# A change to a kernel

A Trainium2 kernel in raw Bass. Each change is traced through the code before it is run; then its result is given, and at the end why.

## The inputs

From the reference program:

~~~python
D_MODEL = 1024
BATCH = 1
SEQ = 1024
DEPTH = 1
DEC_BATCH = 8
DEC_SEQ = 4
PAST_LEN = 4096
PAGE_SIZE = 128
D_MIX = D_MODEL
HG_WIDTH = D_MIX // 2
HG_HEADS = 4
HG_DK = HG_WIDTH // HG_HEADS
HG_DV = HG_DK
HG_CHUNK = 64
NSA_WIDTH = D_MIX - HG_WIDTH
NSA_HEADS = 8
NSA_DK = NSA_WIDTH // NSA_HEADS
NSA_KV_HEADS = 2
NSA_GROUP = NSA_HEADS // NSA_KV_HEADS
CMP_STRIDE = 16
CMP_BLOCK = 32
CMP_PARTS = CMP_BLOCK // CMP_STRIDE
CMP_HIDDEN = 4 * NSA_DK
SLC_BLOCK = 64
SLC_TOPK = 16
WINDOW = 512
WIN_QBLOCK = 128
SLC_QBLOCK = 16
N_KV_SLOTS = 4
D_FF = 2816
CONV_W = 3
EPS = 1e-6
COL_KV = N_KV_SLOTS * NSA_KV_HEADS * NSA_DK
COL_WIN = 2 * NSA_KV_HEADS * NSA_DK
COL_GATE = 3 * NSA_HEADS
SPLITS = (HG_WIDTH, HG_WIDTH, HG_WIDTH, HG_WIDTH, NSA_WIDTH, COL_KV, COL_WIN, COL_GATE)
D_IN = 4 * HG_WIDTH + NSA_WIDTH + COL_KV + COL_WIN + COL_GATE
kernel_name = "hgrn2_nsa_convffn_hybrid_step"
_drawn_inputs = setup_inputs
def setup_inputs(seed: int = 0) -> dict:
    key = jax.random.key(seed)
    ks = jax.random.split(key, 24)
    f32 = jnp.float32
    nrm = lambda k, shape, scale=1.0: scale * jax.random.normal(k, shape, f32)
    n_pages = PAST_LEN // PAGE_SIZE
    n_used = DEC_BATCH * n_pages
    n_pool = n_used + n_used // 4
    win_len = min(WINDOW, PAST_LEN)
    page_table = jax.random.permutation(ks[3], n_pool)[:n_used].reshape(DEC_BATCH, n_pages).astype(jnp.int32)
    return {
        "x_prompt": nrm(ks[0], (BATCH, SEQ, D_MODEL)),
        "x_sample": nrm(ks[1], (DEC_BATCH, DEC_SEQ, D_MODEL)),
        "cache_nsa_kv": nrm(ks[2], (DEPTH, n_pool, PAGE_SIZE, N_KV_SLOTS, NSA_KV_HEADS, NSA_DK)),
        "cache_win_kv": nrm(ks[4], (DEPTH, DEC_BATCH, win_len, 2, NSA_KV_HEADS, NSA_DK)),
        "state_hgrn": nrm(ks[5], (DEPTH, DEC_BATCH, HG_HEADS, HG_DK, HG_DV), 0.3),
        "state_ffn_conv": nrm(ks[6], (DEPTH, DEC_BATCH, CONV_W - 1, D_FF)),
        "page_table": page_table,
        "norm1": 1.0 + nrm(ks[7], (DEPTH, D_MODEL), 0.05),
        "w_in": nrm(ks[8], (DEPTH, D_MODEL, D_IN), D_MODEL ** -0.5),
        "hg_lb_logits": nrm(ks[9], (DEPTH + 1, HG_WIDTH)),
        "hg_norm": 1.0 + nrm(ks[10], (DEPTH, HG_WIDTH), 0.05),
        "cmp_pe": nrm(ks[11], (DEPTH, 2, CMP_PARTS, CMP_STRIDE, NSA_DK), 0.5),
        "cmp_w1": nrm(ks[12], (DEPTH, 2, CMP_PARTS, CMP_STRIDE, NSA_DK, CMP_HIDDEN), (CMP_BLOCK * NSA_DK) ** -0.5),
        "cmp_w2": nrm(ks[13], (DEPTH, 2, CMP_HIDDEN, NSA_DK), CMP_HIDDEN ** -0.5),
        "w_out": nrm(ks[14], (DEPTH, D_MIX, D_MODEL), D_MIX ** -0.5),
        "norm2": 1.0 + nrm(ks[15], (DEPTH, D_MODEL), 0.05),
        "w_gate": nrm(ks[16], (DEPTH, D_MODEL, D_FF), D_MODEL ** -0.5),
        "w_val": nrm(ks[17], (DEPTH, D_MODEL, D_FF), D_MODEL ** -0.5),
        "conv_w": nrm(ks[18], (DEPTH, CONV_W, D_FF), CONV_W ** -0.5),
        "conv_b": nrm(ks[19], (DEPTH, D_FF), 0.02),
        "w_down": nrm(ks[20], (DEPTH, D_FF, D_MODEL), D_FF ** -0.5),
        "norm_f": 1.0 + nrm(ks[21], (D_MODEL,), 0.05),
    }
def setup_inputs(seed=0):
    import zlib
    import numpy as np
    out = dict(_drawn_inputs(seed))
    spreads = {}
    factors = {'conv_b': 5.743}
    for name, (base, spread) in spreads.items():
        noise = np.random.default_rng([zlib.crc32(name.encode()), seed]).standard_normal(out[name].shape)
        drawn = base * np.exp(spread * noise) if base else spread * noise
        out[name] = jnp.asarray(drawn.astype(out[name].dtype))
    for name, factor in factors.items():
        out[name] = (out[name] * factor).astype(out[name].dtype)
    return out
~~~

## The kernel

This version passes the check below. Parts that the changes do not touch are left out, as marked.

~~~python
from contextlib import ExitStack
import concourse.bass as bass
from concourse import mybir
F32 = mybir.dt.float32
F32R = mybir.dt.float32r
I32 = mybir.dt.int32
U32 = mybir.dt.uint32
ALU = mybir.AluOpType
ACT = mybir.ActivationFunctionType
AX = mybir.AxisListType
P = 128
D = 1024
KD = D // P
T = 1024
DB, DS = 8, 4
# ... lines 16 to 40 left out
    def __init__(self, eng, sem, base=0):
        self.eng, self.sem, self.base, self.n = eng, sem, base, 0
# ... lines 43 to 52 left out
    at = np.arange(P + DT)
# ... lines 54 to 74 left out
def project_in(nc, io, keep, scratch, consts_sb):
# ... lines 76 to 94 left out
    nth = [on_act[:n + 1].count(on_act[n]) for n in range(len(units))]
    after_fm = lambda j: len(FM) + j
    block_weights = [("tm", 5, 1), ("tm", 5, 3), ("tm", 5, 5), ("tm", 5, 7), ("tm", 6, 1), ("tm", 6, 3)]
    with ExitStack() as ctx:
        sb = lambda name, shape, dt=F32: ctx.enter_context(nc.sbuf_tensor(name, shape, dt))
        sem = lambda name: counted(ctx.enter_context(nc.semaphore(name)), consts_sb["used"][1])
        with ExitStack() as place:
# ... lines 102 to 136 left out
        w_in_s = consts_sb["soft"]["p1_w_in0"]
# ... lines 138 to 141 left out
        cached = consts_sb["soft"]["p1_cached"]
# ... lines 143 to 221 left out
        x_in3 = [consts_sb["soft"][f"p3_x_in{i}"] for i in range(2)]
        @block.gpsimd
        def _(pool):
            for j, (c, w) in enumerate(GROUPS):
# ... lines 226 to 235 left out
                if j == after_fm(5):
                    pool.wait_ge(hq_out, 16 * 3 * HH)
                    for k in range(2):
                        for q in range(2):
                            pool.dma_start(keep["w1"][:, :, k, q], io["cmp_w1"][0, k, q].rearrange("(s u) d h -> (u d) s h", u=2)
                                           ).then_inc(consts_sb["soft"]["p3_w1_in"], 16)
# ... lines 242 to 244 left out
        def _(act):
# ... lines 246 to 288 left out
            def block_weights_high(s):
                if s == 0:
                    act.wait_ge(consts_sb["soft"]["p3_w1_in"], 64)
# ... lines 292 to 438 left out
def prompt_attention(nc, io, keep, scratch, consts_sb):
# ... lines 440 to 490 left out
    with ExitStack() as ctx:
        sb = lambda name, shape, dt=F32: ctx.enter_context(nc.sbuf_tensor("a4_" + name, shape, dt))
        sem = lambda name: ctx.enter_context(nc.semaphore("p4_" + name))
        vv, kk, qs = keep["vv"], keep["kk"], keep["qs"]
        KT = [keep["KTa"], sb("KTb", [P, 2, 2, T], F32R)]
        Q = [keep["Qa"], sb("Qb", [P, R, T], F32R)]
# ... lines 497 to 519 left out
        t_ready, h_ready, l_ready, pv_ready = (sem(n) for n in ("t_ready", "h_ready", "l_ready", "pv_ready"))
# ... lines 521 to 537 left out
        def _(sp):
            for h in range(R):
# ... lines 540 to 542 left out
                if h == 1:
                    for b in range(DB // 2):
                        for g in range(NG):
                            tok = T + DS * (DB // 2 + b)
                            dst = scratch["o_mix"][tok:tok + DS, HGW + 256 * g:HGW + 256 * g + 256]
                            sp.dma_start(dst.rearrange("t (r d) -> t r d", d=DK), keep["ob"][32 * b + 16 * g:32 * b + 16 * g + 16, 1, :]
                                         ).then_inc(consts_sb["soft"]["p7_o_out"], 16)
            sp.wait_ge(consts_sb["soft"]["p7_o_out"], 256)
            sp.wait_ge(kT_ready, 4)
            sp.wait_ge(vL_ready, 2)
            for k in range(4):
                sp.dma_start(keep["w5a"][:, k], io["w_out"][0, k * P:(k + 1) * P, :]).then_inc(consts_sb["soft"]["p5_w_in0"], 16)
            for a in range(NG * NQ):
# ... lines 556 to 559 left out
                if a == NQ:
                    sp.wait_ge(s_ready, units[NU // 2].fill0)
                    for k in range(4):
                        sp.dma_start(keep["w5b"][:, k], io["w_out"][0, (4 + k) * P:(5 + k) * P, :]).then_inc(consts_sb["soft"]["p5_w_in1"], 16)
                if a == NQ + 4:
                    sp.wait_ge(qL_ready, R)
                    for t in range(2):
                        sp.wait_ge(oT_out[t], 16 * (NQ // 2 + 1))
                        rows = slice(t * P, t * P + P)
                        done = consts_sb["soft"][f"p5_front_in{t}"]
# ... lines 570 to 593 left out
        def _(act):
# ... lines 595 to 620 left out
            def high_of(u, k):
# ... lines 622 to 624 left out
                if u.pair and k == u.groups - 1:
                    if u.qt + u.g > 0:
                        act.wait_ge(pv_ready, pv_before[u.n - 2 if u.qt else u.n - 3])
                    nc.scalar.copy(PcH[:], src).then_inc(h_ready, 1)
                else:
                    if G >= 3:
                        act.wait_ge(pv_ready, pv_of_group[G - 3])
                    nc.scalar.copy(PTH[:, G % 3, :], src).then_inc(h_ready, 1)
            def upper_half(u):
                a = u.g * NQ + u.qt
                act.wait_ge(pv_ready, pv_before[u.n])
# ... lines 636 to 748 left out
        def _(pe):
# ... lines 750 to 800 left out
            def values(u, k):
# ... lines 802 to 818 left out
                last.then_inc(pv_ready, 1)
                if done and not u.pair:
                    nc.tensor.matmul(out, VC[:, 1, u.g, :], PcH[:], start=False, stop=False)
                    nc.tensor.matmul(out, VC[:, 1, u.g, :], PcL[:], start=False, stop=True).then_inc(pv_ready, 1)
# ... lines 823 to 843 left out
def project_out(nc, io, keep, scratch, consts_sb):
    ident, hf = consts_sb["ident"], keep["hf"]
    with ExitStack() as ctx:
        sb = lambda name, shape: ctx.enter_context(nc.sbuf_tensor("a5_" + name, shape, F32))
        sem = lambda name: ctx.enter_context(nc.semaphore("p5_" + name))
# ... lines 849 to 857 left out
        py = [ctx.enter_context(nc.psum_tensor(f"py{i}", [P, 512], F32)) for i in range(4)]
        th = [ctx.enter_context(nc.psum_tensor(f"th{i}", [P, 4, P], F32)) for i in range(2)]
        soft = consts_sb["soft"]
        w_in = [soft["p5_w_in0"], soft["p5_w_in1"]]
        wH_ready, wL_ready, oL_ready = sem("wH_ready"), sem("wL_ready"), sem("oL_ready")
        g2_in, x1_out = sem("g2_in"), [soft["p5_x1_out0"], soft["p5_x1_out1"]]
# ... lines 864 to 882 left out
        def arrived(eng, t):
            if t < FRONT:
                eng.wait_ge(soft[f"p5_front_in{t}"], 48)
# ... lines 886 to 888 left out
        def _(sp):
# ... lines 890 to 907 left out
            sp.dma_start(keep["raw"][:], io["w_gate"][0].rearrange("(k p) n -> p k n", p=P)[:, :, 0:2 * P]).then_inc(soft["p6_wu_in0"], 16)
# ... lines 909 to 938 left out
        def _(act):
# ... lines 940 to 957 left out
            for t in range(NT):
# ... lines 959 to 983 left out
                if t == 8:
                    act.wait_ge(y_ready, 2 * NT)
                    act.wait_ge(soft["p6_wu_in0"], 16)
# ... lines 987 to 1117 left out
def feed_forward(nc, io, keep, scratch, consts_sb):
# ... lines 1119 to 1172 left out
    with ExitStack() as ctx:
        sb = lambda name, shape, dt=F32: ctx.enter_context(nc.sbuf_tensor("a6_" + name, shape, dt))
        sem = lambda name: ctx.enter_context(nc.semaphore("p6_" + name))
# ... lines 1176 to 1178 left out
        with ExitStack() as views:
# ... lines 1180 to 1182 left out
            with ExitStack() as same:
# ... lines 1184 to 1190 left out
        S = sb("S", [P, 2, 4, P])
# ... lines 1192 to 1211 left out
        soft = consts_sb["soft"]
        wu_in = [soft[f"p6_wu_in{a}"] for a in range(2)]
        wd_in = [soft[f"p6_wd_in{i}"] for i in range(RING)]
        front_ready = [sem(f"front_in{j}") for j in range(NGR)]
        a_in = [None, soft["p6_a_in1"], soft["p6_a_in2"]]
# ... lines 1217 to 1740 left out
            for i in range(PIECES):
                n, g = i // NGR, i % NGR
                p, c = n // NQ, n % NQ
                pe.wait_ge(wdL_ready, i + 1)
                if c == 0:
                    pe.wait_ge(aL_ready, NGR * p + g + 1)
                if i == 0:
                    pe.wait_ge(kept, kept_at[LAST - 1, M4, 1])
                if i == NGR:
                    pe.wait_ge(added, len(by_dve))
                if g == 0 and n >= 2:
                    pe.wait_ge(yT_kept, n - 1)
                for o in range(2):
                    for j in range(2):
                        f = 2 * g + j
                        high, low = aH[p][:, f], aL[p][:, f]
                        for part, (w, a) in enumerate(((wdH, high), (wdH, low), (wdL, high))):
                            last = nc.tensor.matmul(acc(n, o), wd_slot(w, i)[:, j, P * o:P * o + P], a, start=(f + part == 0),
                                                    stop=(f == NF - 1 and part == 2))
                last.then_inc(w_used if g < NGR - 1 else d_ready, 1)
                if n >= 1 and g == 1:
                    turn_rows(n - 1)
                if n == 1 and g < 6:
                    turn_tails(g)
            turn_rows(UNITS - 1)
def forget(dve, used):
    nums = sorted(used)
    runs = [n for i, n in enumerate(nums) if i == 0 or nums[i - 1] != n - 1]
    ends = [n for i, n in enumerate(nums) if i + 1 == len(nums) or nums[i + 1] != n + 1]
    for a, b in zip(runs, ends):
        dve.sem_clear(range(a, b + 1))
def select(nc, io, keep, scratch, consts_sb):
    ident = consts_sb["ident"]
    z = scratch["z_tok"]
    NS = 8
    SEL = PAST
    NB = DB // 2
    ROWTOK = 16
    with ExitStack() as ctx:
        sb = lambda name, shape, dt=F32: ctx.enter_context(nc.sbuf_tensor("a5_" + name, shape, dt))
        sem = lambda name: counted(ctx.enter_context(nc.semaphore("p7_" + name)), consts_sb["used"][7])
        SX = [keep["room0"], keep["room1"]]
# ... lines 1783 to 1789 stand in the diff
        sb("kvc_room", [P, DB, 512])
        kvc = keep["kvc"]
        Kw = sb("Kw", [P, DB, 4, 256])
        PwT = sb("PwT", [P, 4, P])
        PnT = sb("PnT", [DS, 2, P])
        vn = sb("vn", [DS, DB, 2, P])
        new_tok, qblk, gates = keep["new_tok"], keep["qblk"], keep["gates_s"]
        knT = sb("knT", [P, 2, DT])
        wmask = sb("wmask", [P, 2 * DS])
        nmask = sb("nmask", [P, DS])
        gmask = sb("gmask", [P, 24])
        rowtok = sb("rowtok", [DT, 2, P])
        rowsum = sb("rowsum", [32, P])
        overlap = sb("overlap", [P, 2, 64])
        gprod = sb("gprod", [P, 2, 24])
        coef = sb("coef", [P, 2, 3, NG])
        Pc = sb("Pc", [P, 256])
        PcT = sb("PcT", [P, 2, 2, P])
        PcS = sb("PcS", [P, 2, 32])
        imp = sb("imp", [32, 62])
        top = sb("top", [32, 8])
        sel = sb("sel", [32, 64])
        c0 = sb("c0", [P, 64])
        sb("behind_c0", [P, 2, 64])
        bm = keep["bm"]
        bmm = sb("bmm", [P, 64])
        col = sb("col", [P, 2, 16])
        den = sb("den", [P, 2, 4])
        warm = sb("warm", [P, 1])
        ob = keep["ob"]
        vv, kk, KT, Q, V2, qs = keep["vv"], keep["kk"], keep["KTa"], keep["Qa"], keep["V2a"], keep["qs"]
        KCH, KCL, VC = keep["KCH"], keep["KCL"], keep["VC"]
        mask_in4, cmask_in4 = sb("mask_in4", [P, 2, P]), PwT[:].rearrange("p c (t n) -> p (c t) n", n=NCP)
        KwT.append(sb("KwT2", [P, 2, 512]))
        kcT_p, vc_p = keep["kcT_p"], keep["vc_p"]
        NBK = NCP - 1
        NQ = T // P
        tr = [ctx.enter_context(nc.psum_tensor(f"r_tr{i}", [P, 512], F32)) for i in range(2)]
        sw = [ctx.enter_context(nc.psum_tensor(f"r_sw{i}", [P, 512], F32)) for i in range(2)]
        sc = [ctx.enter_context(nc.psum_tensor(f"r_sc{i}", [P, 512], F32)) for i in range(2)]
        misc = ctx.enter_context(nc.psum_tensor("r_misc", [P, 512], F32))
        po = ctx.enter_context(nc.psum_tensor("r_po", [P, 512], F32))
        vn_in, rmask_in = sem("vn_in"), sem("rmask_in")
        front_in, blocks_front = consts_sb["soft"]["p7_front_in"], consts_sb["soft"]["p7_blocks_in"]
# ... lines 1834 to 1840 stand in the diff
        w_step, w_max, w_exp, pw_turned, pw_kept = (sem(n) for n in ("w_step", "w_max", "w_exp", "pw_turned", "pw_kept"))
        c_step, c_max, c_exp, c_done, pc_turned, pc_step, pc_kept, imp_ready, k_step, sel_ready, exp_ready = (sem(n) for n in (
            "c_step", "c_max", "c_exp", "c_done", "pc_turned", "pc_step", "pc_kept", "imp_ready", "k_step", "sel_ready", "exp_ready"))
        m_step, m_ready, x_ready, e_ready, pt_turned, pn_turned, pn_kept, pv_ready, side_ready, o_step, o_ready = (sem(n) for n in (
            "m_step", "m_ready", "x_ready", "e_ready", "pt_turned", "pn_turned", "pn_kept", "pv_ready", "side_ready", "o_step", "o_ready"))
        o_out = consts_sb["soft"]["p7_o_out"]
        pt_kept = [sem("pt_kept_dve"), sem("pt_kept_act")]
        kc_clear, kcH_ready, kc_ready = (sem(n) for n in ("kc_clear", "kcH_ready", "kc_ready"))
        mask_in, four_in = consts_sb["soft"]["p7_mask_in"], consts_sb["soft"]["p7_four_in"]
        a_kv_in, a_q_in = sem("a_kv_in"), [sem(f"a_q_in{h}") for h in range(R)]
        kT_ready, kH_ready, kL_ready, vH_ready, qH_ready = (sem("a_" + n) for n in (
            "kT_ready", "kH_ready", "kL_ready", "vH_ready", "qH_ready"))
        q_raw = lambda h: qs[h][0:DK, :] if h < 2 else Kw[0:DK, h - 2].rearrange("p c x -> p (c x)")
        block = ctx.enter_context(nc.Block())
        @block.gpsimd
        def _(pool):
            for dst, src in ((overlap, "c_overlap"), (rowsum, "c_rowsum"), (rowtok, "c_rowtok"), (gmask, "c_gmask")):
                pool.dma_start(dst[:], io[src]).then_inc(mask_in, 16)
            pool.dma_start(mask_in4[:, 0, :], io["c_causal"]).then_inc(four_in, 16)
            pool.dma_start(mask_in4[:, 1, :], io["c_older"]).then_inc(four_in, 16)
            pool.dma_start(cmask_in4, io["c_cmask"]).then_inc(four_in, 16)
        @block.sync
        def _(sp):
            sp.dma_start(nmask[:], io["c_rnmask"]).then_inc(rmask_in, 16)
            sp.dma_start(wmask[:], io["c_rwmask"]).then_inc(rmask_in, 16)
            def blocks_in(G):
                sp.dma_start(kvc[:, NB * G:NB * G + NB, :], scratch["kvc"][NB * G:NB * G + NB].rearrange("b p x -> p b x")).then_inc(kv_in[G], 16)
            def window_in(G):
# ... lines 1869 to 1877 stand in the diff
                    for g in range(NG):
                        tok = T + DS * (NB * G + b)
                        dst = scratch["o_mix"][tok:tok + DS, HGW + 256 * g:HGW + 256 * g + 256]
                        sp.dma_start(dst.rearrange("t (r d) -> t r d", d=DK), ob[32 * b + 16 * g:32 * b + 16 * g + 16, G, :]).then_inc(o_out, 16)
            def keys_in():
                for a in range(2):
                    sp.dma_start(kk[:, a].rearrange("p t g x -> p t (g x)"),
                                 z[0:T, 1280 + 256 * a:1408 + 256 * a].rearrange("(t p) x -> p t x", p=P)).then_inc(a_kv_in, 16)
                for a in range(2):
                    c = 1408 + 256 * a
                    sp.dma_start(vv[:, a], z[0:T, c:c + P].rearrange("(t p) x -> p t x", p=P)).then_inc(a_kv_in, 16)
            def queries_in(h):
                sp.dma_start(q_raw(h), scratch["q_T"][:, h, 0:T]).then_inc(a_q_in[h], 16)
            window_in(0)
# ... lines 1892 to 1909 stand in the diff
        def _(act):
            act.wait_ge(rs_step, 1)
            nc.scalar.activation(rs[:], rs[:], ACT.Sqrt).then_inc(rs_root, 1)
            act.wait_ge(front_in, 48)
            nc.scalar.activation(gates[:], gates[:], ACT.Sigmoid).then_inc(sig_ready, 1)
            nc.scalar.activation(keep["gates"][:], keep["gates_p"][:], ACT.Sigmoid)
            nc.scalar.activation(warm[:], ident[:, 0:1], ACT.Exp)
            def window_keys(G):
                for i in range(NB * G, NB * G + NB):
                    act.wait_ge(kw_turned, i + 1)
                    if i >= NB:
                        act.wait_ge(sw_ready, G)
                    nc.scalar.copy(KwT[i % NB // 2][:, i % 2, :], tr[i % 2][:]).then_inc(kw_kept, 1)
            def block_exps(G):
                act.wait_ge(c_max, G + 1)
                if G >= 1:
                    act.wait_ge(pc_turned, G)
                nc.scalar.activation(Pc[:, 0:NCD - 1], sc[G][:, 0:NCD - 1], ACT.Exp, bias=col[:, G, 0:1], scale=SCALE,
                                     accum_out=col[:, G, 1:2]).then_inc(c_exp, 1)
            def window_exps(G):
                act.wait_ge(w_max, G + 1)
                nc.scalar.activation(Sw[:, G, :], Sw[:, G, :], ACT.Exp, bias=col[:, G, 2:3], scale=SCALE,
                                     accum_out=col[:, G, 3:4]).then_inc(w_exp, 1)
            def probabilities(G):
                act.wait_ge(m_ready, G + 1)
                for i in range(4):
                    act.wait_ge(x_ready, 4 * G + i + 1)
                    n = SEL // 4 + (DS if i == 3 else 0)
                    piece = SX[G][:, SEL // 4 * i:SEL // 4 * i + n]
                    nc.scalar.activation(piece, piece, ACT.Exp, bias=col[:, G, 4:5], scale=SCALE, accum_out=den[:, G, i:i + 1]).then_inc(e_ready, 1)
            def turned(G):
                for i in range(1, 8, 2):
                    act.wait_ge(pt_turned, 8 * G + i + 1)
                    if G == 1 and i == 1:
                        act.wait_ge(pv_ready, NB)
                    nc.scalar.copy(PT[:, 4 * i:4 * i + 4, :].rearrange("p j r -> p (j r)"), tr[i % 2][:]).then_inc(pt_kept[1], 1)
            def compressed_high():
                act.wait_ge(kc_clear, 1)
                nc.scalar.copy(KCH[0:64, :, 0:NBK], kcT_p[:])
                nc.scalar.copy(KCH[64:128, :, 0:NBK], kcT_p[:])
                nc.scalar.copy(VC[0:NBK, 0, :, 0:DK], vc_p[:])
                nc.scalar.copy(VC[64:64 + NBK, 1, :, 0:DK], vc_p[:]).then_inc(kcH_ready, 1)
            def keys_high(e):
                act.wait_ge(kT_ready, e + 1)
                nc.scalar.mul(KT[:, 0, e // 2, 512 * (e % 2):512 * (e % 2) + 512], tr[e % 2][:], SCALE).then_inc(kH_ready, 1)
# ... lines 1955 to 1961 stand in the diff
            block_exps(0)
            window_keys(0)
            probabilities(0)
            turned(0)
            window_exps(0)
            block_exps(1)
            probabilities(1)
            turned(1)
            for e in range(4):
                keys_high(e)
            for a in range(2):
                values_high(a)
            window_keys(1)
            window_exps(1)
            for h in range(R):
                queries_high(h)
        @block.vector
        def _(dve):
            forget(dve, consts_sb["used"][3])
            nc.vector.tensor_scalar(rs[:], rs[:], 1.0 / P, EPS, ALU.mult, ALU.add).then_inc(rs_step, 1)
            nc.vector.memset(sel[:], 1.0)
            nc.vector.memset(Pc[:, NCD - 1:NCD], 0.0)
            ws, cs, ms, ks, pcs, os = (Steps(dve, s) for s in (w_step, c_step, m_step, k_step, pc_step, o_step))
            hj = lambda x: x.rearrange("p (sa hj c) -> p sa hj c", hj=64, c=4)
            def blocks_maximum(G):
                dve.wait_ge(sc_ready, G + 1)
                nc.vector.tensor_tensor(SX[G][:, SEL:], sc[G][:, 256:256 + DS], nmask[:], ALU.add)
                ws(nc.vector.tensor_tensor(Sw[:, G, WIN:], sc[G][:, 260:260 + DS], wmask[:, DS:], ALU.add))
                cs(nc.vector.tensor_reduce(col[:, G, 0:1], sc[G][:, 0:NCD - 1], AX.X, ALU.max, negate=True))
                nc.vector.tensor_scalar(col[:, G, 0:1], col[:, G, 0:1], SCALE, None, ALU.mult).then_inc(c_max, 1)
            def window_maximum(G):
                dve.wait_ge(sw_ready, G + 1)
                nc.vector.tensor_copy(Sw[:, G, DS:WIN], sw[G][:, DS:])
                ws(nc.vector.tensor_tensor(Sw[:, G, 0:DS], sw[G][:, 0:DS], wmask[:, 0:DS], ALU.add))
                ws(nc.vector.tensor_reduce(col[:, G, 2:3], Sw[:, G, :], AX.X, ALU.max, negate=True))
                nc.vector.tensor_scalar(col[:, G, 2:3], col[:, G, 2:3], SCALE, None, ALU.mult).then_inc(w_max, 1)
            def normalize(G):
                dve.wait_ge(c_exp, G + 1)
                cs(nc.vector.reciprocal(col[:, G, 1:2], col[:, G, 1:2]))
                nc.vector.tensor_scalar(Pc[:, 0:NCD - 1], Pc[:, 0:NCD - 1], col[:, G, 1:2], None, ALU.mult).then_inc(c_done, 1)
            def fold(G):
                dve.wait_ge(pc_turned, G + 1)
# ... lines 2004 to 2031 left out
            def turned(G):
                for i in range(0, 8, 2):
                    dve.wait_ge(pt_turned, 8 * G + i + 1)
                    if G == 1 and i == 0:
                        dve.wait_ge(pv_ready, NB)
                    nc.vector.tensor_copy(PT[:, 4 * i:4 * i + 4, :].rearrange("p j r -> p (j r)"), tr[i % 2][:]).then_inc(pt_kept[0], 1)
# ... lines 2038 to 2047 left out
            def combine(G):
                dve.wait_ge(pv_ready, NB * (G + 1))
                dve.wait_ge(side_ready, G + 1)
                out = ob[:, G, :]
                for n, (k, x, c) in enumerate(((1, po, 0), (0, sc[G], 0), (2, sc[G], P))):
# ... lines 2053 to 2084 left out
            nc.vector.tensor_copy(knT[:].rearrange("p a t -> p (a t)"), po[:, 384:448]).then_inc(kn_kept, 1)
# ... lines 2086 to 2099 left out
            gs(nc.vector.tensor_tensor(gprod[:], po[:, 448:496].rearrange("p (a x) -> p a x", a=2), gmask[:].unsqueeze(1).to_broadcast([P, 2, 24]), ALU.mult))
# ... lines 2101 to 2124 left out
        def _(pe):
            def window(G):
                pe.wait_ge(kw_in[G], 16 * NB)
                for b in range(NB * G, NB * G + NB):
                    if b >= NB * G + 2:
# ... lines 2130 to 2133 left out
            def window_score(G):
                pe.wait_ge(kw_kept, NB * G + NB)
                for b in range(NB * G, NB * G + NB):
                    r = 32 * (b % NB)
                    last = nc.tensor.matmul(sw[G][r:r + 32, :], qblk[:, b, :], KwT[b % NB // 2][:, b % 2, :], start=True, stop=True)
                last.then_inc(sw_ready, 1)
            def small_scores(G):
# ... lines 2141 to 2144 left out
                for b in range(NB * G, NB * G + NB):
                    r = 32 * (b % NB)
                    nc.tensor.matmul(sc[G][r:r + 32, 0:256], qblk[:, b, :], kvc[:, b, 0:256], start=True, stop=True)
                for a in range(2):
                    for b in range(NB * G, NB * G + NB):
                        r = 32 * (b % NB)
                        last = nc.tensor.matmul(sc[G][r:r + 32, 256 + DS * a:260 + DS * a], qblk[:, b, :], knT[:, a, DS * b:DS * b + DS], start=True, stop=True)
                last.then_inc(sc_ready, 1)
            def choose(G):
                pe.wait_ge(c_done, G + 1)
                for t in range(2):
                    last = nc.tensor.transpose(misc[:, P * t:P * t + P], Pc[:, P * t:P * t + P], ident[:])
                last.then_inc(pc_turned, 1)
            def importance(G):
                pe.wait_ge(pc_kept, G + 1)
                for t in range(2):
                    last = nc.tensor.matmul(misc[0:32, 256:320], PcS[:, t, :], overlap[:, t, :], start=(t == 0), stop=(t == 1))
                last.then_inc(imp_ready, 1)
            def expand(G):
                pe.wait_ge(sel_ready, G + 1)
                nc.tensor.matmul(misc[:, 320:384], rowsum[:], sel[:], start=True, stop=True).then_inc(exp_ready, 1)
            def window_turn(G):
                pe.wait_ge(w_exp, G + 1)
                for c in range(4):
                    nc.tensor.transpose(sw[G][:, c * P:(c + 1) * P], Sw[:, G, c * P:(c + 1) * P], ident[:])
                nc.tensor.transpose(sc[G][0:DS, 384:512], Sw[:, G, WIN:], ident[:]).then_inc(pw_turned, 1)
            def turn(G):
                for i in range(8):
                    pe.wait_ge(e_ready, 4 * G + i // 2 + 1)
                    if i >= 2:
                        pe.wait_ge(pt_kept[i % 2], 4 * G + i // 2)
                    else:
                        pe.wait_ge(kw_kept, NB)
                    for j in range(4):
                        last = nc.tensor.transpose(tr[i % 2][:, P * j:P * j + P], SX[G][:, P * (4 * i + j):P * (4 * i + j) + P], ident[:])
                    last.then_inc(pt_turned, 1)
                nc.tensor.transpose(sc[G][0:DS, 256:384], SX[G][:, SEL:], ident[:]).then_inc(pn_turned, 1)
            def ready(G):
                pe.wait_ge(pt_kept[0], 4 * G + 4)
                pe.wait_ge(pt_kept[1], 4 * G + 4)
                pe.wait_ge(pn_kept, G + 1)
                if G == 0:
                    pe.wait_ge(vn_in, 32)
                else:
# ... lines 2189 to 2201 stand in the diff
                        last = nc.tensor.matmul(po[r, 0:P], PnT[:, 0, r], vn[:, NB * G + b, 0, :], start=False, stop=True)
                last.then_inc(pv_ready, 1)
            def side_values(G):
                pe.wait_ge(pw_kept, G + 1)
                rows = [(b, slice(32 * (b % NB), 32 * (b % NB) + 32)) for b in range(NB * G, NB * G + NB)]
                for t in range(2):
                    for b, r in rows:
                        nc.tensor.matmul(sc[G][r, 0:P], PcT[:, G, t, r], kvc[:, b, 256 + P * t:256 + P * t + P], start=(t == 0), stop=(t == 1))
                for c in range(4):
                    for b, r in rows:
                        nc.tensor.matmul(sc[G][r, P:2 * P], PwT[:, c, r], Kw[:, b, c, P:2 * P], start=(c == 0), stop=False)
                for b, r in rows:
                    last = nc.tensor.matmul(sc[G][r, P:2 * P], PnT[:, 1, r], vn[:, b, 1, :], start=False, stop=True)
                last.then_inc(side_ready, 1)
            def turn_keys(e):
                if e == 0:
                    pe.wait_ge(a_kv_in, 64)
                elif e >= 2:
                    pe.wait_ge(kL_ready, e - 1)
                for b in range(4):
                    for d in range(2):
                        last = nc.tensor.matmul(tr[e % 2][DK * d:DK * d + DK, b * P:(b + 1) * P], kk[:, e // 2, 4 * (e % 2) + b, 0, :], ident[:], start=True, stop=True)
                last.then_inc(kT_ready, 1)
            pe.wait_ge(front_in, 48)
            for a in range(2):
                last = nc.tensor.transpose(po[:, 384 + DT * a:384 + DT * a + DT], new_tok[:, 256 * a:256 * a + P], ident[0:DT, 0:DT])
            last.then_inc(kn_ready, 1)
            pe.wait_ge(kn_kept, 1)
            small_scores(0)
            choose(0)
            pe.wait_ge(mask_in, 64)
            importance(0)
            expand(0)
            pe.wait_ge(sig_ready, 1)
            for G in range(2):
                last = nc.tensor.matmul(po[:, 448 + 24 * G:472 + 24 * G], rowtok[:, G, :], gates[:], start=True, stop=True)
            last.then_inc(g_ready, 1)
            window(0)
            window_score(0)
            turn(0)
            pe.wait_ge(g_kept, 1)
            ready(0)
            values(0, 0)
# ... lines 2245 to 2268 left out
def compress_and_scan(nc, io, keep, scratch, consts_sb):
# ... lines 2270 to 2272 left out
    NS = 8
# ... lines 2274 to 2279 left out
    with ExitStack() as ctx:
        sb = lambda name, shape, dt=F32: ctx.enter_context(nc.sbuf_tensor("a3_" + name, shape, dt))
        sem = lambda name: counted(ctx.enter_context(nc.semaphore("p3_" + name)), consts_sb["used"][3])
# ... lines 2283 to 2316 left out
        S = sb("S", [P, 2, P])
# ... lines 2318 to 2328 left out
        x_in = [consts_sb["soft"][f"p3_x_in{i}"] for i in range(3)]
# ... lines 2330 to 2342 left out
        sx_in0, sx_in1 = (consts_sb["soft"][f"p7_sx_in{i}"] for i in range(2))
# ... lines 2344 to 2364 left out
        LAST = NS * NU
        PAIRS = NS * DB
# ... lines 2367 to 2446 left out
        def _(sp):
# ... lines 2448 to 2470 left out
            def values(j):
                u, i = j // 4, j % 4
                sp.wait_ge(x_in[j % 3], 32 * (j // 3 + 1))
                sp.dma_start(scratch["v_s"][u // 4, i, :, u % 4], X[j % 3][:, :, :, 384:512]).then_inc(v_out[j % 3], 16)
# ... lines 2475 to 2481 left out
            def first_scores():
# ... lines 2483 to 2488 left out
                for b in range(DB // 2):
                    sp.dma_start(keep["room0"][32 * b:32 * b + 32, 0:PAST].rearrange("r (s x) -> r s x", s=NS),
                                 scratch["s_x"][b].rearrange("s r x -> r s x")).then_inc(sx_in0, 16)
            def second_scores():
# ... lines 2493 to 2498 left out
                for b in range(DB // 2):
                    sp.dma_start(keep["room1"][32 * b:32 * b + 32, 0:PAST].rearrange("r (s x) -> r s x", s=NS),
                                 scratch["s_x"][DB // 2 + b].rearrange("s r x -> r s x")).then_inc(sx_in1, 16)
            def third_values():
# ... lines 2503 to 2505 left out
                sp.dma_start(keep["room2"][:], scratch["v_s"][0, 2]).then_inc(consts_sb["soft"]["p7_v_in2"], 16)
            def first_values(c):
                sp.wait_ge(mm_ready, (2 * (PAIRS + 6), 2 * LAST)[c])
                sp.dma_start(keep["V7"][c][:], scratch["v_s"][0, c]).then_inc(consts_sb["soft"][f"p7_v_in{c}"], 16)
            def first_blocks():
# ... lines 2511 to 2513 left out
                sp.dma_start(keep["kvc"][:, 0:DB // 2], scratch["kvc"][0:DB // 2].rearrange("b p x -> p b x")
                             ).then_inc(consts_sb["soft"]["p7_blocks_in"], 16)
# ... lines 2516 to 2531 left out
            for dst, src in ((keep["new_tok"][:], z[T:TOK, 1280:1792]), (keep["gates_s"][:], z[T:TOK, 1792:1816]),
                             (keep["gates_p"][:], z[0:T, 1792:1816].rearrange("(t p) n -> p t n", p=P))):
                sp.dma_start(dst, src).then_inc(consts_sb["soft"]["p7_front_in"], 16)
# ... lines 2535 to 2537 left out
            for at in range(LAST):
                u, s = at // NS, at % NS
                if at == NS:
# ... lines 2541 to 2586 left out
        def _(act):
# ... lines 2588 to 2605 left out
            def hidden(u, k):
                act.wait_ge(mm_ready, 2 * (NS * u + NS - 1) + k + 1)
# ... lines 2608 to 2629 left out
            def high_parts(at, k):
                u, s = at // NS, at % NS
# ... lines 2632 to 2646 left out
            act.wait_ge(consts_sb["soft"]["p3_w1_in"], 64)
            for s in range(SPLIT, NS):
# ... lines 2649 to 2652 left out
            for at in range(LAST):
                u, s = at // NS, at % NS
# ... lines 2655 to 2658 left out
                for k in range(2):
                    if at + 1 < LAST:
                        high_parts(at + 1, k)
                    if s == NS - 1:
# ... lines 2663 to 2671 left out
        def _(dve):
# ... lines 2673 to 2737 left out
            def low_parts(at, k):
                u, s = at // NS, at % NS
# ... lines 2740 to 2754 left out
            def queries(u):
                if u >= 2:
                    dve.wait_ge(s_ready, NS * (u - 1))
# ... lines 2758 to 2764 left out
            for s in range(SPLIT, NS):
# ... lines 2766 to 2791 left out
            for at in range(LAST):
                u, s = at // NS, at % NS
# ... lines 2794 to 2829 left out
        def _(pe):
            def turn(at, kind):
                u, s = at // NS, at % NS
# ... lines 2833 to 2848 left out
            def project(at, k):
                u, s = at // NS, at % NS
# ... lines 2851 to 2854 left out
                for m in range(2 if u < DB else 1):
                    out = ph[2 * k + m][:].rearrange("p (g n) -> p g n", g=NG)
                    for q in range(2):
                        for part, (w, x) in enumerate(((w1H, XTH), (w1L, XTH), (w1H, XTL))):
                            flags = {"start": s + q + part == 0, "stop": s == NS - 1 and q == 1 and part == 2}
# ... lines 2860 to 2869 left out
            def score(at):
                u, s = at // NS, at % NS
# ... lines 2872 to 2908 left out
            def bias_rows():
                for s in range(NS):
                    if s >= SPLIT:
                        pe.wait_ge(w1L_ready, s - SPLIT + 1)
                    for k, row in enumerate((hg, st)):
                        for q in range(2):
                            for part, w in enumerate((w1H, w1L)):
                                last = nc.tensor.matmul(row[0:2, 0:256], pe2[:, 16 * k + 8 * q + s, :], w[:, s, k, q, :],
                                                        start=(q + s + part == 0), stop=(q == 1 and s == NS - 1 and part == 1))
# ... lines 2918 to 2986 left out
            for at in range(LAST):
                u, s = at // NS, at % NS
# ... lines 2989 to 3023 left out
def hybrid_step(nc, io):
    with ExitStack() as ctx:
        sb = lambda name, shape: ctx.enter_context(nc.sbuf_tensor(name, shape, F32))
        scratch = {
            "z_tok": nc.dram_tensor("z_tok", [TOK, 1816], F32).ap(),
            "q_T": nc.dram_tensor("q_T", [64, NH, TOK], F32).ap(),
            "x1": nc.dram_tensor("x1", [TOK, D], F32).ap(),
            "o_T": nc.dram_tensor("o_T", [HGW, T], F32).ap(),
            "o_mix": nc.dram_tensor("o_mix", [TOK, D], F32).ap(),
            "s_x": nc.dram_tensor("s_x", [DB, 8, 32, 512], F32).ap(),
            "v_s": nc.dram_tensor("v_s", [2, 4, P, DB // 2, 2, 4, P], F32).ap(),
            "a_T": nc.dram_tensor("a_T", [FF // P, P, TOK], F32).ap(),
            "hq": nc.dram_tensor("hq", [3, HH, P, TOK], F32).ap(),
            "kvc": nc.dram_tensor("kvc", [DB, P, 512], F32).ap(),
        }
        consts = {"ident": sb("ident", [P, P]), "in": ctx.enter_context(nc.semaphore("ident_in"))}
# ... lines 3040 to 3044 left out
        consts["soft"] = {n: ctx.enter_context(nc.semaphore(n)) for n in (
# ... lines 3046 to 3049 left out
        keep = {"hg_ss": sb("hg_ss", [P, NT, HH])}
        with ExitStack() as mid:
            keep["kcT_p"] = mid.enter_context(nc.sbuf_tensor("kcT_p", [DK, NG, NCP - 1], F32))
            keep["vc_p"] = mid.enter_context(nc.sbuf_tensor("vc_p", [NCP - 1, NG, DK], F32))
            with ExitStack() as views:
# ... lines 3055 to 3057 left out
            with ExitStack() as later:
                with ExitStack() as raw:
                    keep["room0"] = raw.enter_context(nc.sbuf_tensor("room0", [P, PAST + DS], F32))
                    keep["room1"] = raw.enter_context(nc.sbuf_tensor("room1", [P, PAST + DS], F32))
                    keep["room2"] = raw.enter_context(nc.sbuf_tensor("room2", [P, DB // 2, 2, 4, P], F32))
                keep["X"] = [later.enter_context(nc.sbuf_tensor(f"X{i}", [P, 2, 4, 512], F32)) for i in range(2)]
                later.enter_context(nc.sbuf_tensor("behind_X", [P, 16], F32))
                with ExitStack() as raw:
                    keep["w1"] = raw.enter_context(nc.sbuf_tensor("w1", W1_SHAPE, F32))
                keep["w1L"], keep["w1H"] = (later.enter_context(nc.sbuf_tensor(n, W1_SHAPE, F32R)) for n in ("w1L", "w1H"))
            with ExitStack() as views:
                views.enter_context(nc.sbuf_tensor("before_kvc", [P, 32816], F32))
                keep["kvc"] = views.enter_context(nc.sbuf_tensor("kvc_front", [P, DB, 512], F32))
            keep["V7"] = []
            for i, before in enumerate((18384, 26576)):
                with ExitStack() as views:
                    views.enter_context(nc.sbuf_tensor(f"before_V{i}", [P, before], F32))
                    keep["V7"].append(views.enter_context(nc.sbuf_tensor(f"V7_{i}", [P, DB // 2, 2, 4, P], F32)))
            with ExitStack() as views:
                views.enter_context(nc.sbuf_tensor("before_tail", [P, 51560], F32))
                keep["qblk"] = views.enter_context(nc.sbuf_tensor("qblk", [P, DB, 32], F32))
                keep["new_tok"] = views.enter_context(nc.sbuf_tensor("new_tok", [DT, 512], F32))
                keep["gates_s"] = views.enter_context(nc.sbuf_tensor("gates_s", [DT, 24], F32))
                keep["gates_p"] = views.enter_context(nc.sbuf_tensor("gates_p", [P, NT - 1, 24], F32))
            with ExitStack() as low:
                keep["qn"] = low.enter_context(nc.sbuf_tensor("qn", [64, NH, TOK], F32))
                keep["qh"] = low.enter_context(nc.sbuf_tensor("qh", [P, HH, TOK], F32))
                keep["fg"] = low.enter_context(nc.sbuf_tensor("fg", [P, HH, TOK], F32))
                project_in(nc, io, keep, scratch, consts)
            compress_and_scan(nc, io, keep, scratch, consts)
            with ExitStack() as both:
                at = lambda stack, name, shape, dt=F32: stack.enter_context(nc.sbuf_tensor(name, shape, dt))
                with ExitStack() as views:
                    keep["vv"] = at(views, "vv", [P, 2, NT - 1, P])
                    keep["kk"] = at(views, "kk4", [P, 2, NT - 1, 2, DK])
                    at(views, "behind_kk", [P, DS])
                    keep["KTa"] = at(views, "KTa", [P, 2, 2, T], F32R)
                    at(views, "behind_KTa", [P, DS])
                    keep["Qa"] = at(views, "Qa", [P, R, T], F32R)
                with ExitStack() as views:
                    keep["w5a"] = at(views, "w5a", [P, 4, D])
                at(both, "room0_place", [P, PAST + DS])
                at(both, "room1_place", [P, PAST + DS])
                with ExitStack() as views:
                    keep["w5b"] = at(views, "w5b", [P, 4, D])
# ... lines 3103 to 3108 stand in the diff
                keep["KCH"], keep["KCL"] = (at(both, n, [P, NG, NCP], F32R) for n in ("KCH", "KCL"))
                keep["mask"], keep["cmask"] = at(both, "mask", [P, 2, P], F32R), at(both, "cmask", [P, (NT - 1) * NCP], F32R)
                keep["eye"], keep["gates"] = at(both, "eye", [P, P], F32R), at(both, "gates4", [P, NT - 1, 24])
                keep["ob"] = at(both, "ob7", [P, 2, DK])
                select(nc, io, keep, scratch, consts)
                prompt_attention(nc, io, keep, scratch, consts)
        with ExitStack() as high:
            at = lambda stack, name, shape, dt=F32: stack.enter_context(nc.sbuf_tensor(name, shape, dt))
            HW = TOK // 4
            with ExitStack() as views:
                keep["y_rows0"], keep["junk"] = at(views, "y_rows0", [P, 3, D]), at(views, "junk", [P, QW])
            with ExitStack() as views:
                keep["raw1"] = at(views, "raw_odd", [P, KD, 2 * P])
                keep["U"] = [at(views, f"U{i}", [P, 2 + T + DB * (2 + DS)]) for i in range(2)]
            with ExitStack() as views:
                at(views, "hf0_place", [P, KD, 2 * HW])
                keep["C"] = [at(views, f"C{i}", [P, TOK]) for i in range(2)]
                keep["wdL"] = at(views, "wdL", [P, 4, 512], F32R)
            hf = keep["hf"] = at(high, "hf", [P, 2, KD, 2 * HW])
            with ExitStack() as views:
                keep["aT02"] = at(views, "aT02", [P, FF // P, PW])
            with ExitStack() as views:
                keep["aL02"] = at(views, "aL02", [P, FF // P, PW], F32R)
            b0a = at(high, "b0a", [P, 4, 2, 4, HW], F32R)
            with ExitStack() as front:
                keep["conv_rows"] = at(front, "conv_rows", [P, FF])
            keep["raw"] = at(high, "raw", [P, KD, 2 * P])
            with ExitStack() as views:
                keep["wdH"] = at(views, "wdH", [P, 4, 512], F32R)
            b0b = at(high, "b0b", [P, 1, 2, 4, HW], F32R)
            at(high, "behind_b0b", [P, 8])
            with ExitStack() as views:
                keep["ring"] = [at(views, f"ring{i}", [P, 2, 4, P], F32R) for i in range(4)]
            with ExitStack() as views:
                keep["y_rows1"] = at(views, "y_rows1", [P, 3, D])
            keep["oH"] = at(high, "oH", [P, 2, KD, P], F32R)
            keep["oL"] = at(high, "oL", [P, 2, KD, P], F32R)
            keep["cw"] = at(high, "cw", [P, FF // P, 4 + 2 * DB])
            keep["b"] = {(0, m): b0a[:, m] if m < 4 else b0b[:, 0] for m in range(5)}
            keep["quarter"] = lambda c, k, side: hf[:, c, 4 * k:4 * k + 4, HW * side:HW * side + HW]
            keep["BH"] = lambda c, m: keep["b"][c, m][:, 0]
            keep["BL"] = lambda c, m: keep["b"][c, m][:, 1]
            project_out(nc, io, keep, scratch, consts)
# ... lines 3152 to 3177 left out
~~~

## The check

Each version is built for the chip and then run in the instruction-level simulator with its race detector on. The run must end, and the outputs must be finite and agree with the reference within bounds. A version can fail by a data race, a semaphore race, a deadlock, NaN or inf, wrong values, a read of memory that it has not written, or a refusal by the build. The simulator fills memory that was never written with NaN and refuses most reads of bytes that still belong to an earlier tile.

## Change 1, to the kernel above

~~~diff
--- before.py
+++ after.py
@@ -1783,7 +1783,10 @@
         sb("V0_place", [P, NB, 2, 4, P])
         PT = sb("PT", [P, 2 * ROWTOK, P])
         sb("V1_place", [P, NB, 2, 4, P])
-        V = keep["V7"] + [keep["room2"]]
+        V = keep["V7"] + [keep["room2"], keep["V3"]]
+        v_room = (0, 1, 2, 3, 0, 1, 2, 0)
+        v_fill = [v_room[:c + 1].count(v_room[c]) for c in range(NS)]
+        v_freed = {4: 1, 5: 2, 6: 3, 7: 5}
         KwT = [sb("KwT", [P, 2, 512])]
         Sw = sb("Sw", [P, 2, WIN + DS])
         sb("behind_Sw", [P, 88])
@@ -1834,7 +1837,7 @@
         kv_in, kw_in = ([sem(f"{n}{i}") for i in range(2)] for n in ("kv_in", "kw_in"))
         rs_step, rs_root = sem("rs_step"), sem("rs_root")
         rs = keep["hg_ss"]
-        v_in = [consts_sb["soft"][f"p7_v_in{i}"] for i in range(3)]
+        v_in = [consts_sb["soft"][f"p7_v_in{i}"] for i in range(3)] + [sem("v_in3")]
         kn_ready, kn_kept, sig_ready, g_ready, g_step, g_kept = (sem(n) for n in (
             "kn_ready", "kn_kept", "sig_ready", "g_ready", "g_step", "g_kept"))
         kw_turned, kw_kept, sw_ready, sc_ready = (sem(n) for n in ("kw_turned", "kw_kept", "sw_ready", "sc_ready"))
@@ -1869,9 +1872,9 @@
                 for b in range(NB * G, NB * G + NB):
                     sp.dma_start(Kw[:, b], io["cache_win_kv"][0, b].rearrange("(c p) s g d -> p c (s g d)", p=P)).then_inc(kw_in[G], 16)
             def values_in(c):
-                if c >= 3:
-                    sp.wait_ge(pv_ready, c - 2)
-                sp.dma_start(V[c % 3][:], scratch["v_s"][c // 4, c % 4]).then_inc(v_in[c % 3], 16)
+                if c in v_freed:
+                    sp.wait_ge(pv_ready, v_freed[c])
+                sp.dma_start(V[v_room[c]][:], scratch["v_s"][c // 4, c % 4]).then_inc(v_in[v_room[c]], 16)
             def out(G):
                 sp.wait_ge(o_ready, G + 1)
                 for b in range(NB):
@@ -1892,18 +1895,18 @@
             for a in range(2):
                 sp.dma_start(vn[:, :, a, :], z[T:TOK, 1408 + 256 * a:1408 + 256 * a + P].rearrange("(b t) n -> t b n", t=DS)).then_inc(vn_in, 16)
             blocks_in(1)
+            values_in(3)
             window_in(1)
-            values_in(3)
             sp.wait_ge(pn_turned, 1)
             keys_in()
+            for c in (4, 5, 6):
+                values_in(c)
+            sp.wait_ge(pv_ready, NB)
             for h in range(2):
                 queries_in(h)
-            values_in(4)
-            values_in(5)
             sp.wait_ge(side_ready, 1)
             for h in range(2, R):
                 queries_in(h)
-            values_in(6)
             out(0)
             values_in(7)
         @block.scalar
@@ -1955,7 +1958,7 @@
             def values_high(a):
                 nc.scalar.copy(V2[:, a, :, 0:DK], vv[:, a, :, 0:DK]).then_inc(vH_ready, 1)
             def queries_high(h):
-                act.wait_ge(pv_ready, 6)
+                act.wait_ge(pv_ready, 7)
                 act.wait_ge(a_q_in[h], 16)
                 nc.scalar.copy(Q[0:DK, h, :], q_raw(h)).then_inc(qH_ready, 1)
             compressed_high()
@@ -2189,13 +2192,13 @@
                     pe.wait_ge(o_ready, G)
             def values(G, i):
                 c = 4 * G + i
-                pe.wait_ge(v_in[c % 3], 16 * (c // 3 + 1))
+                pe.wait_ge(v_in[v_room[c]], 16 * v_fill[c])
                 for t in range(4):
                     for h in range(2):
                         n = 2 * (4 * i + t) + h
                         for b in range(NB):
                             r = slice(32 * b, 32 * b + 32)
-                            last = nc.tensor.matmul(po[r, 0:P], PT[:, n, r], V[c % 3][:, b, h, t, :], start=(n == 0), stop=False)
+                            last = nc.tensor.matmul(po[r, 0:P], PT[:, n, r], V[v_room[c]][:, b, h, t, :], start=(n == 0), stop=False)
                 if i == 3:
                     for b in range(NB):
                         r = slice(32 * b, 32 * b + 32)
@@ -3103,6 +3106,8 @@
                 at(both, "room2_place", [P, DB // 2, 2, 4, P])
                 with ExitStack() as views:
                     keep["o_front"], keep["x_front"] = (at(views, n, [P, 2, D]) for n in ("o_front", "x_front"))
+                with ExitStack() as views:
+                    keep["V3"] = at(views, "V7_3", [P, DB // 2, 2, 4, P])
                 keep["qs"] = [at(both, f"qs{i}", [P, T]) for i in range(2)]
                 keep["V2a"] = at(both, "V2a", [P, 2, NT - 1, P], F32R)
                 keep["VC"] = at(both, "VC", [P, 2, NG, P], F32R)
~~~

### Trace

1. The hunks, in order.
   - Hunk 1: `V` gains `keep["V3"]` as a fourth room. `v_room`, `v_fill` and `v_freed` are new tables.
   - Hunk 2: `v_in` gains `sem("v_in3")`, a fourth counter.
   - Hunk 3: `values_in` takes room, counter and wait from the tables instead of `c % 3`.
   - Hunk 4: on SP, piece 3 moves ahead of `window_in(1)`. Pieces 4, 5 and 6 follow `keys_in()`. A wait on `pv_ready` for `NB` precedes `queries_in(0)` and `queries_in(1)`. Piece 7 stays last.
   - Hunk 5: `queries_high` waits for `pv_ready` 7 instead of 6.
   - Hunk 6: PE `values` uses the same tables for its wait and its operand.
   - Hunk 7: `V7_3`, shape [P, 4, 2, 4, 128], is a view opened after `room2_place`.

2. Tables. `v_room` is (0,1,2,3,0,1,2,0). The prefix counts give `v_fill` = 1,1,1,1,2,2,2,3. PE waits, piece by piece: room 0 for 16, room 1 for 16, room 2 for 16, room 3 for 16, room 0 for 32, room 1 for 32, room 2 for 32, room 0 for 48. The first fills of rooms 0 to 2 come from the earlier phase through `p7_v_in0` to `p7_v_in2`, each adding 16. SP adds 16 for every other piece, so each count is reached exactly.

3. Are refills guarded by the right reader? Each `values(G, i)` contributes one `last.then_inc(pv_ready, 1)`, so `pv_ready` equals c + 1 after piece c.
   - Piece 4 overwrites piece 0 and waits 1.
   - Piece 5 overwrites piece 1 and waits 2.
   - Piece 6 overwrites piece 2 and waits 3.
   - Piece 7 overwrites piece 4 and waits 5.
   - Piece 3 has no entry in `v_freed` and goes into a room with no earlier piece.

   The Trainium skill's DMA page warns that two in-flight DMAs sharing a semaphore can satisfy a count jointly. Here the second fill of room 0 is issued only after PE has passed the wait for 16, and the third only after it has passed 32. No counter has two fills in flight.

4. Where does `V3` lie? It holds 4·2·4·128 = 4096 floats, 16384 bytes per partition. After `room2_place` the stack `both` places `qs` (2 × 1024 floats) and `V2a` (2·8·128 = 2048 floats), 4096 in all. `V3` therefore covers exactly `qs0`, `qs1` and `V2a`, and stops before `VC`. Offsets from the start of `room0`, with each 4100-float room taking 4104: 2 × 4104 + 4096 = 12304 to 16400. `V7_0` starts at 18384, `V7_1` at 26576, `kvc` at 32816 and the tail at 51560, so none of the prefetched tiles meets it. `room2` ends at 12304. The new view is popped and adds no lasting space.

5. Does an earlier phase still use those bytes? In `later`, X0 and X1 end at 8192, `behind_X` at 8208, and `w1` follows over this range. Those belong to `compress_and_scan`, whose block is closed before `select` opens its own. The prefetches that outlive it name `room0`, `room1`, `room2`, `V7`, `kvc` and the tail, all outside 12304 to 16400.

6. Is `scratch["v_s"][0, 3]` complete without the former wait on `pv_ready`? The old wait of 1 spoke of PE reading piece 0, not of the store of piece 3. The store is in the earlier phase at j = 3 on `v_out[0]`. The waits on `v_out` are in lines left out, but the removed wait was about the room, which is now another one. The prefetches of pieces 0 to 2 lie in that phase too, so the reading of `v_s` behind its stores depends on those lines before and after.

7. Who writes `qs` while `V3` is live? `queries_in(0)` and `queries_in(1)` write `qs[h][0:DK, :]`. In front of them stands `sp.wait_ge(pv_ready, NB)`, NB = 4, and `pv_ready` 4 is the completion of `values(0, 3)`, the only reader of `V3`. Closed.

8. Who writes `V2a`? ACT does in `values_high`, with no direct wait on `pv_ready`. Its order is `turned(1)`, four `keys_high`, then `values_high`. In `turned(1)` stands `if G == 1 and i == 1: act.wait_ge(pv_ready, NB)`, again 4, earlier on the same engine. The high half is ordered behind the read. The low half on DVE lies in lines left out. DVE's own `turned(1)` has the same wait at i = 0; whether a `V2` write precedes it is not printed. A low part is the difference from the high part, which points to `vH_ready`.

9. Who overwrites room 2? `Qa` sits behind vv/kk (4096 + 4) and KTa (4096 + 4), each pair taking 4104, at 8208 to 12304, exactly room 2. The last piece there is now 6, finished at `pv_ready` 7, and `queries_high` waits 7. The old threshold would have been one short for this schedule; the hunk matches. Low query parts presumably follow `qH_ready`; those lines are also absent. Rooms 0 and 1 are `V7_0` and `V7_1`, which no query or key view touches.

10. Did any write lose a wait it had by accident? `keys_in` fills vv and kk over `room0`, that is `SX[0]`. Formerly `values_in(3)` put `pv_ready` 1 in front. It still has `sp.wait_ge(pn_turned, 1)`, and that increment sits on the last transpose reading `SX[0][:, SEL:]`. The Trainium skill's TensorE page states that matmuls complete in program order, so all reads of `SX[0]` are past. `queries_in(2)` and `queries_in(3)` write `Kw` 0 and 1 behind `side_ready` 1, as `side_values(0)` needs. `window_in(1)` writes `Kw` 4 to 7, which no half-0 instruction reads.

11. Can SP stall a consumer for ever? Pieces 0 to 2 are present, and piece 3 is issued before any wait that depends on `pv_ready`. So `pv_ready` can reach 4 with SP standing anywhere from `pn_turned` on. Pieces 4, 5 and 6 need 1, 2 and 3, and then SP waits 4. Afterwards come `side_ready` 1 and `o_ready` 1 in `out(0)`, both half-0 products needing nothing later from SP. Piece 7 needs 5, and piece 4 is already issued. PE's `ready(1)` waits `o_ready` 1, a half-0 product.

12. Does the 7 on ACT close a cycle? `queries_high` is last on ACT. `pv_ready` 7 needs piece 6, issued at 3, and the `PT` copies from ACT's earlier `turned(1)`. Lines 2245 to 2268 hide the PE order, but nothing printed on PE waits for `qH_ready`.

13. Semaphore budget. `select` makes about 60 of its own, now one more, recorded in `used[7]` through `counted`, so a clearing by that set includes it. `v_in3` is consumed inside `select`. Lower totals on `p7_v_in1` (now 32 instead of 48) matter only to a later reader, and none is printed. How the allocator hands out numbers is not printed.

14. Weighing. Refill thresholds, fill counts, the exact 4096-float overlay and both later writers agree. The riskiest new access is the load of piece 3 into the bytes of `qs` and `V2a`. It is closed by `sp.wait_ge(pv_ready, NB)` on SP and by `act.wait_ge(pv_ready, NB)` in `turned(1)`. The remaining doubt is an unprinted early DVE write to `V2a` or `Qa`, which would be a data race, and the extra semaphore number. The forecast is a pass.

Verdict before the run: it passes the check (chance of passing: 84 in 100).

### Result

The version passed the check. It also gave the right result on a Trainium2 chip.

## Why change 1 passed

A near version failed with a data race:

~~~text
RaceCondition: Single-core race (core 0)
WRITE(Qa) without proper synchronization with prior op READ(room2) which is PE instruction #6662, but this WRITE is only synchronized with PE instructions through #6661.
Prior Instruction I-14033 :  PE Matmult wait:S[p7_v_in2]>=32 out=[dt.float32@r_po_set:[[512, 32], [1, 128]]] in=[dt.float32@room2_set:[[4096, 128], [1, 128]], dt.float32@a5_PT_set+2048:[[4096, 128], [1, 32]]] start_tensor_calc=False stop_tensor_calc=False tile_size=(128, 32) tile_position=(0, 0) 
[cut]
~~~

From that version to this one:

~~~diff
--- before.py
+++ after.py
@@ -1959,5 +1959,5 @@
                 nc.scalar.copy(V2[:, a, :, 0:DK], vv[:, a, :, 0:DK]).then_inc(vH_ready, 1)
             def queries_high(h):
-                act.wait_ge(pv_ready, 6)
+                act.wait_ge(pv_ready, 7)
                 act.wait_ge(a_q_in[h], 16)
                 nc.scalar.copy(Q[0:DK, h, :], q_raw(h)).then_inc(qH_ready, 1)
~~~

The place most exposed is room 2, whose bytes `Qa` reuses: `room2` and `Qa` both span 8208 to 12304 floats from the same base. In the old rotation (`c % 3`) room 2 held pieces 2 and 5, so `act.wait_ge(pv_ready, 6)` covered its last reader. With `v_room` it holds 2 and 6. `values` raises `pv_ready` once per piece, so piece 6 is finished only at 7, and `act.wait_ge(pv_ready, 7)` in `queries_high` supplies that.

The near version kept 6. Its message names WRITE(Qa) against READ(room2), PE instruction #6662, with ordering only through #6661. The reader waits for `p7_v_in2` at 32, room 2's second fill, and reads `PT` at element 2048, which is n = 16, the first matmul of piece 6. The writer's id is not named; it is likely the copy into `Q[0:DK, h, :]` in `queries_high`, since that wait is the only line that differs.

The other new overlay, `V3` on `qs` and `V2a`, is kept by `sp.wait_ge(pv_ready, NB)` and by ACT's wait in `turned(1)`; removing either was not run. The deciding rule, that a room's new writer must be ordered behind its last reader, comes from the code and the message.

The trace in hindsight. The forecast was right. Step 9 decided it: it placed `Qa` exactly on room 2 and found that the old threshold "would have been one short", which the near version's race bears out. Step 6 is false where it says "The store is in the earlier phase at j = 3 on `v_out[0]`": `values(j)` writes `v_s[0, 3]` for u = 0 to 3, so j = 3, 7, 11 and 15, on `v_out` 0, 1, 2 and 0. Steps 6, 8, 9, 12 and 13 leaned on left-out lines: waits for those stores, the low halves on DVE, PE's order and semaphore numbering. The simulator's pass settles these doubts for the checker; the separate chip run gave the right result.

To carry over. When a change alters which piece uses a buffer last, recompute the wait of every later tile laid over that buffer, including writers on other engines, and not only the waits of the refills.
